# A change to a kernel

A Trainium2 kernel in raw Bass. Each change is traced through the code before it is run; then its result is given, and at the end why.

## The inputs

From the reference program:

~~~python
D_MODEL = 1024
BATCH = 1
SEQ = 256
DEPTH = 1
N_META = 16
D_MIX = D_MODEL
D_HYENA = D_MIX // 2
D_HGRN = D_MIX - D_HYENA
HYENA_ORDER = 2
SHORT_CONV = 3
FILTER_EMB = 33
FILTER_BANDS = (FILTER_EMB - 1) // 2
FILTER_HIDDEN = 64
DECAY_TARGET = 1e-2
FAST_DECAY_PCT = 0.3
SLOW_DECAY_PCT = 1.5
HGRN_HEAD_DIM = 128
HGRN_HEADS = D_HGRN // HGRN_HEAD_DIM
CHUNK = 64
N_GROUPS = 8
EXPERTS_PER_GROUP = 8
N_EXPERTS = N_GROUPS * EXPERTS_PER_GROUP
TOP_K = 2
D_EXPERT = D_MODEL // 2
MOE_BLOCK = 128
D_HYENA_PROJ = (HYENA_ORDER + 1) * D_HYENA
D_HGRN_PROJ = 5 * D_HGRN
D_IN_PROJ = D_HYENA_PROJ + D_HGRN_PROJ
EPS = 1e-6
DEPTH_2 = 2
N_MEM = 256
N_BRANCH = 5
BRANCH_WIDTH = D_MODEL // 2
N_HEADS = 4
HEAD_DIM = BRANCH_WIDTH // N_HEADS
SB_BLOCK = 128
GMLP_BLOCK = 128
GM_GROUPS = 4
CONV_WIDTH = 4
ROPE_BASE = 10000.0
_first_inputs = second_inputs
_narrow_inputs = second_inputs
_drawn_inputs = setup_inputs
def setup_inputs(seed=0):
    out = dict(first_inputs(seed))
    for name, value in second_inputs(seed + 1).items():
        if name != "x":
            out[name + "_2"] = value
    return out
def setup_inputs(seed=0):
    import zlib
    import numpy as np
    out = dict(_drawn_inputs(seed))
    spreads = {}
    factors = {'lb_bwd': 4.615,
     'b_fgate_2': 26.088,
     'hgrn_norm': 3.975,
     'filt_freq': 3.375,
     'hyena_norm': 2.772,
     'norm_ffn': 3.011}
    for name, (base, spread) in spreads.items():
        noise = np.random.default_rng([zlib.crc32(name.encode()), seed]).standard_normal(out[name].shape)
        drawn = base * np.exp(spread * noise) if base else spread * noise
        out[name] = jnp.asarray(drawn.astype(out[name].dtype))
    for name, factor in factors.items():
        out[name] = (out[name] * factor).astype(out[name].dtype)
    return out
~~~

## The kernel

This version passes the check below. Parts that the changes do not touch are left out, as marked.

~~~python
import math
from contextlib import ExitStack
import numpy as np
import concourse.bass as bass
from concourse import mybir
F32 = mybir.dt.float32
I32 = mybir.dt.int32
ALU = mybir.AluOpType
ACT = mybir.ActivationFunctionType
AX = mybir.AxisListType.X
P = 128
D = 1024
# ... lines 13 to 61 left out
HEAD_SUMS = ((4, 0), (4, 1), (2, 1), (6, 0))
# ... lines 63 to 71 left out
OUT_BANK = (2, 1, 0, 5, 0, 1, 0, 1)
# ... lines 73 to 92 left out
def shape_constants():
# ... lines 94 to 96 left out
    c.add("ones", np.ones((P, P)))
# ... lines 98 to 118 left out
    earlier = np.zeros((P, SEQ))
# ... lines 120 to 221 left out
def norm_sum(pe, ones, squares, n, out, done):
    for k in range(n):
        last = pe.matmul(out, ones, squares[:, k, :], start=(k == 0), stop=(k == n - 1))
# ... lines 225 to 228 left out
def build_program(nc, d, spot):
    with ExitStack() as ctx:
# ... lines 231 to 240 left out
        ps = ctx.enter_context(nc.psum_tensor("ps", [P, 8, 512], F32))
        lay = Layout(arena)
        n_const = sum(w for _, w in spot["shape"].values())
        const = lay.take(n_const)
        param1 = lay.take(sum(w for _, w in spot["first"].values()))
# ... lines 246 to 249 left out
        w_param2 = sum(w for _, w in spot["layer"].values())
# ... lines 251 to 259 left out
        ident, ones, eps = C("ident"), C("ones"), C("eps")
# ... lines 261 to 286 left out
        class Plan:
            def __init__(self, l, unit_base, job_base):
# ... lines 289 to 300 left out
                for _ in range(2):
# ... lines 302 to 330 left out
        n_lc = sum(w for _, w in spot["late"].values())
# ... lines 332 to 391 left out
        x_sum = [la.take(4, P) for _ in range(4)]
# ... lines 393 to 395 left out
        y_sum = [la.take(2, P) for _ in range(4)]
        u11, u21, u22 = (la.take(HALF) for _ in range(3))
# ... lines 398 to 403 left out
        def P2(l, name, i=0, rows=P, row=0):
            at, w = spot["layer"][name]
            return param2[row:row + rows, l * w_param2 + at + i:l * w_param2 + at + i + 1]
        def LC(name):
            at, w = spot["late"][name]
            return late[:, at:at + w]
        def job_done(eng, j):
            eng.wait_ge(sem("job"), j + 1)
        def evacuated(eng, j):
            if j >= 0:
                eng.wait_ge(sem(f"job_out{j % 2}"), j // 2 + 1)
        w3_in = [nc.alloc_semaphore(f"w3_in{i}") for i in range(6)]
        def bank_of(name, j):
            return (4 if name == "gm_v" else 0) + j % 2
        def unit_evacuated(eng, plan, name):
            last = 1 if name in ON_TOKENS else 3
            if plan.step[name] == 1:
                evacuated(eng, plan.job(name, last - 1))
            evacuated(eng, plan.job(name, last))
        def unit_slot(u):
            key = unit_key[u]
            return ring[:, SLOT2[key], :] if key < RING2 else ring[:, key, :] if key < RING - 1 else early[:, :]
        def layer_unit(sp, u):
            sp.dma_start(unit_slot(u), d["w_layers"][u]).then_inc(w3_in[unit_key[u]], 16)
        def unit_loaded(eng, u):
            eng.wait_ge(w3_in[unit_key[u]], 16 * unit_nth[u])
        def gate_blocks(plan, b):
            lo, hi = (unit_slot(plan.merge_unit + 3 * b + i).rearrange("p (k n) -> p k n", n=D) for i in range(2))
            return lo[:, :, 0:HALF], lo[:, :, HALF:D], hi[:, :, 0:HALF], hi[:, :, HALF:D]
        def up_blocks(plan, b):
            t = unit_slot(plan.merge_unit + 3 * b + 2).rearrange("p (k n) -> p k n", n=D)
            return t[:, 0:2, 0:HALF], t[:, 0:2, HALF:D], t[:, 2:4, 0:HALF], t[:, 2:4, HALF:D]
        def quarters(x):
            n = x.shape[1] // 2
            return x[:, 0:n, 0:P], x[:, n:2 * n, 0:P], x[:, 0:n, P:SEQ], x[:, n:2 * n, P:SEQ]
        branch_y = {4: ("xa_y", NH), 0: ("sb_y", NH), 1: ("ml_y", 1), 3: ("rt_y", 1), 2: ("gm_y", 1)}
        def layers_sync(sp):
            for plan in plans:
                l, names = plan.l, plan.merge_unit - plan.unit_base
                def used(gates, ups=0):
                    if gates > 0:
                        sp.wait_ge(sem("gate_prod"), 7 * NBR * l + gates)
                    if ups > 0:
                        sp.wait_ge(sem("up_prod"), 7 * NBR * l + ups)
                for i in range(names):
                    if l == 0 and i < RING2:
                        continue
                    if i >= RING2:
                        job_done(sp, plan.job_ends[i - RING2] - 1)
                    elif i == 0:
                        sp.wait_ge(sem("gate_prod"), 7 * NBR * l - 2)
                    else:
                        sp.wait_ge(sem("up_prod"), 7 * NBR * l)
                    layer_unit(sp, plan.unit_base + i)
                    if i == 8:
                        if l:
                            sp.wait_ge(sem("gate_prod"), 7 * NBR * l)
                        layer_unit(sp, plan.merge_unit + 1)
                job_done(sp, plan.job_ends[names - 3] - 1)
                layer_unit(sp, plan.merge_unit)
                job_done(sp, plan.job_ends[names - 2] - 1)
                layer_unit(sp, plan.merge_unit + 2)
                job_done(sp, plan.job_ends[names - 1] - 1)
                layer_unit(sp, plan.merge_unit + 5)
                sp.wait_ge(sem("rt_h"), NH * (l + 1))
                layer_unit(sp, plan.merge_unit + 4)
                sp.wait_ge(sem("rt_y"), l + 1)
                layer_unit(sp, plan.merge_unit + 3)
                for b in range(2, NBR):
                    used(7 * (b - 2) + 5)
                    layer_unit(sp, plan.merge_unit + 3 * b)
                    used(7 * (b - 1), 7 * (b - 1))
                    layer_unit(sp, plan.merge_unit + 3 * b + 1)
                    layer_unit(sp, plan.merge_unit + 3 * b + 2)
                used(7 * (NBR - 2) + 5)
                layer_unit(sp, plan.out_unit)
                used(7 * (NBR - 1))
                layer_unit(sp, plan.out_unit + 1)
            out = d["out"].rearrange("(k p) t -> p k t", p=P)
            for k in range(0, KD, 2):
# ... lines 484 to 489 stand in the diff
                def w(name, per, k):
                    pe.wait_ge(sem(name), l * per + k)
                def unit_in(u):
                    unit_loaded(pe, u)
                def strip(name, s, lhs=an):
                    u = plan.unit_at[name]
                    if s == 0:
                        unit_in(u)
                    t = unit_slot(u).rearrange("p (s k m) -> p s k m", s=4, k=KD)
                    j = job(name, s)
                    evacuated(pe, j - 2)
                    for k in range(KD):
                        if (name, s) == ("sb_q", 0):
                            w("pre_n", KD, k + 1)
                        last = pe.matmul(ps[:, j % 2, 0:SEQ], t[:, s, k, :], lhs[:, k, :], start=(k == 0), stop=(k == KD - 1))
                    last.then_inc(sem("job"), 1)
                def on_tokens(name, m, lhs=an):
                    u = plan.unit_at[name]
                    if m == 0:
                        unit_in(u)
                    t = unit_slot(u).rearrange("p (s k m) -> p s k m", s=4, k=KD)
                    j = job(name, m)
                    if name != "sb_v":
                        evacuated(pe, j - 2)
                    for k in range(KD):
                        last = pe.matmul(ps[:, bank_of(name, j), :], lhs[:, k, m * P:(m + 1) * P], t[:, :, k, :], start=(k == 0), stop=(k == KD - 1))
                    last.then_inc(sem("job"), 1)
# ... lines 517 to 522 stand in the diff
                    w("x_gain", KD, k + 1)
                    for m in range(2):
                        last = pe.matmul(ps[:, bank_of("gm_v", m), :], x_gain[:, k, m * P:(m + 1) * P], t[:, :, k, :], start=(k == 0), stop=(k == KD - 1))
                        if k == KD - 1:
                            last.then_inc(sem("job"), 1)
                w("pre_sum", 1, 1)
                last = pe.matmul(ps[:, 3, 0:SEQ], ones, an[:, 0, :], start=True, stop=True)
                if l == 0:
                    last = pe.matmul(ps[:, 3, SEQ:2 * SEQ], ones, post_sq[:, 0, :], start=True, stop=True)
                last.then_inc(sem("ss_pre"), 1)
                on_tokens("sb_v", 0, x_gain)
                w("pre_r", 1, 1)
                for m in range(2):
                    last = pe.matmul(ps[:, 2, m:m + 1], rstd[0:1, m * P:(m + 1) * P], ones[0:1, 0:1], start=True, stop=True)
                last.then_inc(sem("col_ps"), 1)
                on_tokens("sb_v", 1, x_gain)
                project("sb_q")
                project("sb_k")
                def causal_pair(out, lhs, rhs):
                    pe.matmul(out[:, 0:SEQ], lhs(0), rhs[:, 0:SEQ], start=True, stop=True)
                    return pe.matmul(out[:, SEQ:3 * P], lhs(1), rhs[:, P:SEQ], start=True, stop=True)
                def causal_sum(out, lhs, weights):
                    pe.matmul(out, lhs(0), weights[:, 0:SEQ], start=True, stop=False, skip_group_check=True)
                    return pe.matmul(out[:, P:SEQ], lhs(1), weights[:, SEQ:3 * P], start=False, stop=True, skip_group_check=True)
                def sb_logits(hd):
                    if hd >= 2:
                        w("sb_zc", NH, hd - 1)
                    causal_pair(ps[:, 2 + hd % 2, :], lambda kt: sb_k[:, hd, kt * P:(kt + 1) * P], sb_q[:, hd, :]).then_inc(sem("sz_ps"), 1)
                unit_evacuated(pe, plan, "sb_k")
                w("pre_col", 1, 1)
                sb_logits(0)
                w("gm_n", 1, 1)
                for g in range(4):
                    for nb in range(2):
                        last = pe.matmul(ps[:, 6 + g // 2, (g % 2) * SEQ + nb * P:(g % 2) * SEQ + (nb + 1) * P], gm_v[:, nb, g * P:(g + 1) * P],
                                         gm_ws[:, g, :], start=True, stop=True)
                last.then_inc(sem("gm_ps"), 1)
                unit_evacuated(pe, plan, "sb_v")
                w("gm_mix", 4, 4)
                for hd in range(NH):
                    if hd + 1 < NH:
                        sb_logits(hd + 1)
                    strip("sb_z", hd)
                    w("sb_sp", NH, hd + 1)
                    bank = ps[:, 4 + hd % 2, :]
                    pe.matmul(bank[:, 0:3 * P], C("notbefore"), sb_sp, start=True, stop=False, skip_group_check=True)
                    pe.matmul(bank[:, P:SEQ], ones, sb_sp[:, SEQ:3 * P], start=False, stop=True, skip_group_check=True).then_inc(sem("sr_ps"), 1)
                    strip("xa_q", hd)
                    w("sb_e", NH, hd + 1)
                    if hd >= 2:
                        w("sb_y", NH, hd - 1)
                    causal_sum(ps[:, 6 + hd % 2, 0:SEQ], lambda kt: sb_v[:, kt, hd * P:(hd + 1) * P], sb_w).then_inc(sem("so_ps"), 1)
                mk, mv = (mem_k1, mem_v1) if l else (mem_k0, mem_v0)
                def xa_logits(hd):
                    if hd >= 2:
                        w("xa_e", 2 * NH, 2 * hd - 2)
                    for st in range(2):
                        last = pe.matmul(ps[:, 2 + hd % 2, st * SEQ:(st + 1) * SEQ], xa_q[:, hd, st * P:(st + 1) * P], mk[:, hd, :], start=True, stop=True)
                    last.then_inc(sem("xl_ps"), 1)
                unit_evacuated(pe, plan, "xa_q")
                w("sb_y", NH, NH)
                xa_logits(0)
                project("xa_z")
                for hd in range(NH):
                    if hd + 1 < NH:
                        xa_logits(hd + 1)
                    strip("ml_q", hd)
                    w("xa_p", NH, hd + 1)
                    if hd >= 2:
                        w("xa_t", NH, hd - 1)
                    for st in range(2):
                        for mt in range(2):
                            last = pe.transpose(ps[:, 4 + hd % 2, mt * SEQ + st * P:mt * SEQ + (st + 1) * P],
                                                xa_l[:, hd % 2, st, mt * P:(mt + 1) * P], ident)
                    last.then_inc(sem("xt_ps"), 1)
                    strip("ml_k", hd)
                    w("xa_t", NH, hd + 1)
                    if hd >= 2:
                        w("xa_y", NH, hd - 1)
                    for mt in range(2):
# ... lines 603 to 632 left out
                for hd in range(NH):
# ... lines 634 to 640 left out
                    causal_sum(ps[:, 4 + hd % 2, SEQ:2 * SEQ], lambda kt: ones, ml_w[:, hd % 2, :]).then_inc(sem("mo_ps"), 1)
# ... lines 642 to 672 left out
                def product(bank, lhs, rhs, first, done):
                    n = lhs.shape[1]
                    for k in range(n):
                        last = pe.matmul(ps[:, bank, :], lhs[:, k, :], rhs[:, k, :], start=(first and k == 0), stop=(k == n - 1), skip_group_check=True)
                    last.then_inc(sem(done), 1)
                def turn(tt, half, bank):
                    for c in range(4):
                        at = half * HALF + c * P
                        last = pe.transpose(ps[:, bank, c * P:(c + 1) * P], merged[:, tt, at:at + P], ident)
# ... lines 682 to 753 left out
                def out_rows(i, rows):
                    t = unit_slot(plan.out_unit + i // 4).rearrange("p (s k m) -> p s k m", s=4, k=KD)
                    bank, first, ends = OUT_BANK[i], rows[0] in (0, 4) and (i >= 4 or rows[0] == 4), rows[-1] == KD - 1 if i >= 4 else rows[-1] == 3
                    for k in rows:
                        last = pe.matmul(ps[:, bank, 0:SEQ], t[:, i % 4, k, :], turned[:, k, :], start=(first and k == rows[0]),
# ... lines 759 to 779 left out
                pe.matmul(ps[:, 2, 0:SEQ], ones, post_sq[:, 0, :], start=True, stop=False)
                w("post_sq", KD, KD)
                pe.matmul(ps[:, 2, 0:SEQ], ones, post_sq[:, KD - 1, :], start=False, stop=True).then_inc(sem("ss_post"), 1)
        def layers_act(act):
# ... lines 784 to 786 left out
            for plan in plans:
# ... lines 788 to 838 left out
                def sb_softplus(hd):
# ... lines 840 to 846 left out
                    act.activation(sb_sp, sb_sp, ACT.Ln, bias=ones[:, 0:1]).then_inc(sem("sb_ln"), 1)
# ... lines 848 to 877 left out
                link(act.activation(wide_flat, wide_flat, ACT.Ln, bias=ones[:, 0:1]))
# ... lines 879 to 882 left out
                act.activation(ml_g[0:4, 2, :], ml_g[0:4, 2, :], ACT.Ln, bias=ones[0:4, 0:1]).then_inc(sem("mg_l"), 1)
# ... lines 884 to 935 left out
                def sigmoid(b, i, tile):
                    w("gate_m", Q, 4 * b + i + 1)
                    link(act.activation(tile, tile, ACT.Ln, bias=ones[:, 0:1]))
                    act.activation(tile, tile, ACT.Exp, scale=-1.0).then_inc(sem("gate_r"), 1)
                def turn(i, tt, half, bank):
                    w("turn_ps", 4, i + 1)
                    act.copy(turned[:, 4 * half:4 * half + 4, tt * P:(tt + 1) * P], ps[:, bank, :].rearrange("p (c t) -> p c t", t=P)).then_inc(sem("turned"), 1)
# ... lines 943 to 987 left out
        def layers_dve(dve):
            vc = Chain(dve, sem("dve_layer_chain"))
            link, tick = vc.link, vc.tick
            link(dve.tensor_scalar(mean_of, ones, 1.0 / P, None, ALU.mult))
            for plan in plans:
# ... lines 993 to 1225 left out
                def add_product(b, i, tile, bank, product, copied, done):
                    w(product, G, 7 * b + (2, 4, 7)[i])
                    w(copied, U, 3 * b + (1, 3, 2)[i])
                    dve.tensor_tensor(tile, ps[:, bank, :], tile, ALU.add).then_inc(sem(done), 1)
# ... lines 1230 to 1319 left out
        vt = [m1.take(HALF) for _ in range(NCH - 1)]
# ... lines 1321 to 1333 left out
        f_rel, f_cum, f_q, f_kk = (m5.take(2, T) for _ in range(4))
# ... lines 1335 to 1387 left out
        def _(sp):
# ... lines 1389 to 1481 left out
        def _(pe):
# ... lines 1483 to 1535 left out
            for o in range(2):
                bank = [spectrum_bank(o, i) for i in range(5)]
                for i in range(4):
                    if o == 1 and i >= 1:
                        pe.wait_ge(sem("odd_part"), 1) if i == 2 else pe.wait_ge(sem("spectrum"), 2 if i == 1 else 4)
                    pe.matmul(ps[:, bank[i], :], basis[:, i, :], filt[:, i % 2, 2 * (i // 2) + o, :], start=True, stop=False)
                for i in range(4):
                    last = pe.matmul(ps[:, bank[i], :], tail_basis[32 * i:32 * i + 32, :], filt[32 * i:32 * i + 32, 2, 2 * (i // 2) + o, :],
# ... lines 1544 to 1547 left out
                for tt in range(3):
                    rows = P if tt < 2 else 32
                    for i, sine in enumerate((0, 1, 1, 0)):
                        last = pe.matmul(ps[32 * i:32 * i + 32, bank[4], :], rest_basis[0:rows, sine, tt, :],
# ... lines 1552 to 1612 left out
            def head_sum(hd):
                bank, half = HEAD_SUMS[hd]
                pe.wait_ge(sem("sq_head"), hd + 1)
                pe.matmul(ps[:, bank, half * SEQ:(half + 1) * SEQ], ones, head_sq[:, hd, :], start=True, stop=True).then_inc(sem("ss_head"), 1)
# ... lines 1617 to 1624 left out
            for it in range(2 * NH):
# ... lines 1626 to 1646 left out
                if it == 2 * NH - 1:
                    pe.wait_ge(sem("sq_hy"), 1)
                    norm_sum(pe, ones, hyena_sq, 4, ps[:, 2, 0:SEQ], sem("ss_hy"))
# ... lines 1650 to 1699 left out
            def token_squares():
                pe.wait_ge(sem("sum_ffn"), 1)
                pe.wait_ge(sem("sq_ffn"), KD)
                for i, squares in enumerate((token_sq, out_sq[:, KD - 1, :])):
                    for tt in range(2):
                        last = pe.matmul(ps[:, 7, tt:tt + 1], squares[:, tt * P:(tt + 1) * P], ones[:, 0:1],
                                         start=(i == 0 and tt == 0), stop=(i == 1), skip_group_check=True)
                last.then_inc(sem("ss_ffn"), 1)
            def tokens_turned():
                for n, bank in enumerate((3, 6, 4, 5)):
                    tt, half = n % 2, n // 2
                    for c in range(4):
                        last = pe.transpose(ps[:, bank, c * P:(c + 1) * P], an[:, 4 * half + c, tt * P:(tt + 1) * P], ident)
                    last.then_inc(sem("xn_ps"), 1)
            pe.wait_ge(sem("sum_mem"), 1)
            pe.matmul(ps[:, 7, 0:SEQ], ones, mem_sq[0][:, 0, :], start=True, stop=True).then_inc(sem("ss_mem"), 1)
# ... lines 1716 to 1745 left out
            pe.matmul(ps[:, 7, NE:2 * NE], ones, chosen[:, 0, :], start=True, stop=False)
            pe.matmul(ps[:, 7, NE:2 * NE], C("before"), chosen[:, 1, :], start=False, stop=True)
            pe.matmul(ps[:, 7, 2 * NE:3 * NE], ones, chosen[:, 0, :], start=True, stop=False)
            pe.matmul(ps[:, 7, 2 * NE:3 * NE], ones, chosen[:, 1, :], start=False, stop=True).then_inc(sem("slots_ps"), 1)
# ... lines 1750 to 1755 left out
                last.then_inc(sem("scatter_ps"), 1)
            def expert_weights(it, v, first, tail):
                s = FIRST_SLOT.get(v) if first else (v + 2) % RING
                if tail and v in (9, 11):
                    pe.wait_ge(sem("tail9" if v == 9 else "tail11_0"), 16)
                elif not first:
                    pe.wait_ge(sem(f"w2_in{s // 2 * 2}"), it * 32 + (v // RING + 1) * 16)
                elif v == 3:
                    pe.wait_ge(sem("spot_in"), 16)
                    return spot_w
                elif v == 11:
                    pe.wait_ge(sem("early_in"), 16)
                    pe.sem_inc(sem("w2_in0"), 16)
                    return early[:, :]
                else:
                    pe.wait_ge(sem(f"w2_in{s}"), 32 if v >= 7 else 16)
                return ring[:, s, :]
            def expert_group(it, mem_job=None, tail=False):
                if mem_job == 0:
                    pe.wait_ge(sem("xn"), 4)
                    pe.wait_ge(sem("first_hot"), 1)
                else:
                    pe.wait_ge(sem("onehot"), it + 1)
                    pe.wait_ge(sem("scattered"), 4 * it)
                for k in range(KD):
                    for tt in range(2):
                        last = pe.matmul(ps[:, 4 + k // 4, (k % 4) * P:(k % 4 + 1) * P], xn[:, tt, k * P:(k + 1) * P],
                                         onehot[:, tt, :], start=(tt == 0), stop=(tt == 1))
                last.then_inc(sem("gather_ps"), 1)
                if mem_job == 0:
                    pe.wait_ge(sem("onehot"), 1)
                for tt in range(2):
                    last = pe.transpose(ps[:, 7, tt * P:(tt + 1) * P], weighted[:, tt, :], ident)
                last.then_inc(sem("back_ps"), 1)
                for v in range(8):
                    if v in (0, 2):
                        pe.wait_ge(sem("xg"), 2 * it + 1 + v // 2)
                    w = expert_weights(it, v, mem_job == 0, tail).rearrange("p (k e n) -> p k e n", k=2, n=FE)
                    for k in range(2):
                        for e in range(GRP):
                            last = pe.matmul(ps[CAP * e:CAP * (e + 1), v // 4, :], xg[:, (v % 4) * 2 + k, CAP * e:CAP * (e + 1)],
                                             w[:, k, e, :], start=(v % 4 == 0 and k == 0), stop=(v % 4 == 3 and k == 1))
                    last.then_inc(sem("unit_free"), 1)
                    if v == 3 and mem_job == 0:
                        pe.sem_inc(sem("mem_ps"), 1)
                    elif v == 3 and mem_job is not None:
                        l, n = mem_job // (NH + 2), mem_job % (NH + 2)
                        pe.wait_ge(sem(f"in_mem_w{n // NH}"), 16 * (l + 1))
                        pe.wait_ge(sem(f"mem_t{l}"), KD)
                        tokens = an if l else mem_t0
                        t = mem_w[n // NH].rearrange("p (s k m) -> p s k m", s=4, k=KD)
                        for k in range(KD):
                            if n < NH:
                                last = pe.matmul(ps[:, 6, 0:SEQ], t[:, n, k, :], tokens[:, k, :], start=(k == 0), stop=(k == KD - 1))
                            else:
                                m = n - NH
                                last = pe.matmul(ps[:, 6, :], tokens[:, k, m * P:(m + 1) * P], t[:, :, k, :], start=(k == 0), stop=(k == KD - 1))
                        last.then_inc(sem("mem_ps"), 1)
                pe.wait_ge(sem("mid"), it + 1)
                if mem_job is not None:
                    pe.wait_ge(sem("mem_kv"), mem_job + 1)
                for c in range(FE // P):
                    last = pe.transpose(ps[:, 6, c * P:(c + 1) * P], mid[:, c * P:(c + 1) * P], ident)
                last.then_inc(sem("mid_ps"), 1)
                pe.wait_ge(sem("mid_t"), it + 1)
                for v in range(8, 12):
                    if v > 8:
                        scatter(it, v - 9)
                    w = expert_weights(it, v, mem_job == 0, tail).rearrange("p (c e n) -> p c e n", c=4, n=SEQ)
                    q = v - 8
                    for c in range(4):
                        if tail and v == 11 and c == 2:
                            pe.wait_ge(sem("tail11_1"), 16)
                        for e in range(GRP):
                            last = pe.matmul(ps[CAP * e:CAP * (e + 1), 2 + q % 2, 0:SEQ], mid_t[:, c, CAP * e:CAP * (e + 1)],
                                             w[:, c, e, :], start=(c == 0), stop=(c == 3))
                    last.then_inc(sem("unit_free"), 1)
                scatter(it, 3)
            for it in range(PEELED):
                expert_group(it, it)
            pe.wait_ge(sem("rounds"), 1)
            more_rounds = pe.value_load(rounds[0:1, 0:1], min_val=0, max_val=SEQ // CAP - 1)
# ... lines 1838 to 1843 stand in the diff
            act.preload_act_table_set(LN_EXP)
            for k in range(KD):
                if k % 4 == 0:
                    act.wait_ge(sem(f"in_h{k // 4}"), 16)
                act.activation(a[:, k, :], h[:, k, :], ACT.Square).then_inc(sem("squares"), 1)
            act.wait_ge(sem("ss_mix"), 1)
            norm_rstd(act, ac, rstd, ps[:, 3, 0:T], D, eps_early, sem("rstd_mix"))
            act.wait_ge(sem("hid_arg"), 1)
            act.activation(hid, hid, ACT.Sin).then_inc(sem("hid_act"), 1)
            def log_forget(it):
                hd, bwd, b = it // 2, it % 2, it % 2
                act.activation(f_rel[:, b, :], hg[:, 4 + 4 * bwd + hd, :], ACT.Ln, bias=lb[:, bwd, 0, hd:hd + 1],
                               scale=lb[:, bwd, 1, hd:hd + 1]).then_inc(sem("log_f"), 1)
            def scan_exp(it):
                b = it % 2
                act.wait_ge(sem("cum"), it + 1)
                act.activation(f_q[:, b, :], f_rel[:, b, :], ACT.Exp).then_inc(sem("scan_exp"), 1)
                act.activation(f_kk[:, b, :], f_rel[:, b, :], ACT.Exp, scale=-1.0).then_inc(sem("scan_exp"), 1)
                act.activation(decay[:, b, :], decay[:, b, :], ACT.Exp).then_inc(sem("scan_exp"), 1)
            def conv_stage(n):
                o, part = n // 8, n % 8 - 1
                if part in (0, 1):
                    act.wait_ge(sem("uf_ps"), 3 * o + part + 1)
                    if o:
                        act.wait_ge(sem("conv_ps"), 4)
                    act.copy(uf[:, 1, part, :], ps[:, FOLD_BANK[part][1], :]).then_inc(sem("odd_in"), 1)
            act.wait_ge(sem("hid_arg"), 2)
            act.activation(hid, hid, ACT.Sin).then_inc(sem("hid_act"), 1)
            act.wait_ge(sem("in_const"), 16)
            for n in range(RAW, WOVEN + 1):
                j = strip_of(n)
                if n == 20:
                    act.wait_ge(sem("strip_out0"), 7)
                    log_forget(0)
                if n == 21:
                    scan_exp(0)
                if n == LEAD:
                    for o in range(2):
                        act.wait_ge(sem("spectrum_ps"), 2 * o + 1)
                        for part in range(2):
                            act.copy(spectra[:, 1, 2 * o + part, :], ps[:, spectrum_bank(o, 2 * part + 1), :]).then_inc(sem("odd_part"), 1)
                        act.wait_ge(sem("spectrum_ps"), 2 * o + 2)
                        act.copy(spectra[:, 2, 2 * o, :], ps[:, spectrum_bank(o, 4), :]).then_inc(sem("spectrum_rest"), 1)
                    act.wait_ge(sem("rope_arg"), 2)
                    act.activation(xr(rope), xr(rope), ACT.Sin).then_inc(sem("rope"), 1)
                    act.preload_act_table_set(LN_EXP)
                    act.wait_ge(sem("lb_diff"), 1)
                    act.activation(lb[:, :, 0, :], lb[:, :, 0, :], ACT.Exp).then_inc(sem("lb_exp"), 1)
                act.wait_ge(sem("strip"), n + 1)
                if n == WOVEN:
                    act.wait_ge(sem("convolved"), 5)
                    act.copy(padded[:, j % 4, 1:T + 1], ps[:, 3, 0:T]).then_inc(sem("late_out"), 1)
                elif j < HY:
                    act.wait_ge(sem("convolved"), j - 3)
                    act.copy(padded[:, j % 4, 1:T + 1], strip_at(n)).then_inc(sem(f"strip_out{n % 2}"), 1)
                elif 24 <= j < 28:
                    act.copy(hg[:, j - HY, :], strip_at(n)).then_inc(sem(f"strip_out{n % 2}"), 1)
                else:
                    act.activation(sig[:, n % 2, :], strip_at(n), ACT.Exp, scale=-1.0).then_inc(sem("strip_exp"), 1)
                if n >= LEAD and n % 2:
                    conv_stage((n - LEAD) // 2)
            for c in range(NCH):
                act.wait_ge(sem("vt_ps"), c + 1)
                act.copy(vt[c][0:CHH, :], ps[0:CHH, VT_BANK[c], :]).then_inc(sem("vt"), 1)
            def head_squares(hd):
                act.wait_ge(sem("head"), hd + 1)
                act.activation(head_sq[:, hd, :], hg[:, 4 + hd, META:T], ACT.Square).then_inc(sem("sq_head"), 1)
            def head_rstd(hd):
                act.wait_ge(sem("ss_head"), hd + 1)
                bank, half = HEAD_SUMS[hd]
                norm_rstd(act, ac, head_sq[:, hd, :], ps[:, bank, half * SEQ:(half + 1) * SEQ], P, eps, sem("rstd_head"))
            def between(it, i):
                kind, n = BETWEEN[2 * it + i]
                if kind == "conv":
                    conv_stage(n)
                if kind != "strip":
                    return
                j = strip_of(n)
                act.wait_ge(sem("strip"), n + 1)
                if j < HY:
# ... lines 1924 to 1979 left out
            for n, bank in enumerate((3, 6, 4, 5)):
                tt, half = n % 2, n // 2
                act.wait_ge(sem("xn_ps"), n + 1)
                act.activation(xn[:, tt, half * 512:(half + 1) * 512], ps[:, bank, :], ACT.Copy, scale=tok_col[:, tt:tt + 1]).then_inc(sem("xn"), 1)
# ... lines 1984 to 2010 left out
        def _(dve):
# ... lines 2012 to 2392 left out
                        dve.wait_ge(sem("scatter_ps"), it * 4 + q + 1)
                        dve.tensor_tensor(x_tok[:, 2 * q:2 * q + 2, :], x_tok[:, 2 * q:2 * q + 2, :], ps[:, 4 + q, :].rearrange("p (k t) -> p k t", k=2),
                                          ALU.add).then_inc(sem("scattered"), 1)
# ... lines 2396 to 2401 left out
                    dve.wait_ge(sem("scattered"), it * 4 + 4)
# ... lines 2403 to 2409 left out
        with nc.Block() as block:
            @block.sync
            def _(sp):
                layers_sync(sp)
            @block.tensor
            def _(pe):
                layers_pe(pe)
            @block.scalar
            def _(act):
                layers_act(act)
            @block.vector
            def _(dve):
# ... lines 2422 to 2502 left out
~~~

## The check

Each version is built for the chip and then run in the instruction-level simulator with its race detector on. The run must end, and the outputs must be finite and agree with the reference within bounds. A version can fail by a data race, a semaphore race, a deadlock, NaN or inf, wrong values, a read of memory that it has not written, or a refusal by the build. The simulator fills memory that was never written with NaN and refuses most reads of bytes that still belong to an earlier tile. The race detector takes semaphore waits and drains, with what follows from them, as order. Queue order serves between TensorE's matmuls and transposes, except in the row-tile case below; on another engine it does not order a compute instruction's write after an earlier compute instruction's read, whatever the distance. It also counts as data races, when nothing orders them, two engines on one PSUM bank and 32-partition quadrant, reads included; two matmuls from different row tiles of one tiling mode into one bank and quadrant; and two Pool instructions in which different Q7 cores both read or both write the same 16 partitions, the cores being counted from each operand's start partition. A wait on an engine's compute instruction covers its earlier compute instructions. Most reads of SBUF or PSUM bytes last written under another tensor's name are refused, padding included.

## Change 1, to the kernel above

~~~diff
--- before.py
+++ after.py
@@ -484,6 +484,9 @@
                 sp.wait_ge(sem("x_out"), ((LAYERS - 1) * KD + k) // 2 + 1)
                 sp.dma_start(out[:, k:k + 2, :], x_tok[:, k:k + 2, :]).then_inc(sem("out"), 16)
             sp.wait_ge(sem("out"), 16 * KD // 2)
+        def hold_clock(pe, bank, n):
+            for _ in range(n):
+                pe.matmul(ps[:, bank, 0:P], ones, ones, start=True, stop=True)
         def layers_pe(pe):
             for plan in plans:
                 l, job = plan.l, plan.job
@@ -517,6 +520,7 @@
                 def project(name, lhs=an):
                     for i in range(2 if name in ON_TOKENS else 4):
                         (on_tokens if name in ON_TOKENS else strip)(name, i, lhs)
+                hold_clock(pe, 7, 12 if l else 6)
                 unit_in(plan.unit_at["gm_v"])
                 t = unit_slot(plan.unit_at["gm_v"]).rearrange("p (s k m) -> p s k m", s=4, k=KD)
                 for k in range(KD):
@@ -1838,6 +1842,7 @@
             with pe.Fori(PEELED, more_rounds * NGRP + NGRP - 1) as it:
                 expert_group(it)
             expert_group(pe.snap(more_rounds * NGRP + NGRP - 1), tail=True)
+            hold_clock(pe, 0, 4)
         @block.scalar
         def _(act):
             ac = Chain(act, sem("act_chain"))
~~~

### Trace

1. Hunks.
   - Hunk 1 defines `hold_clock(pe, bank, n)`: n matmuls into `ps[:, bank, 0:P]` (512 bytes per partition, all 128 partitions), both operands `ones`, no semaphore.
   - Hunk 2 calls it at the head of each layer, bank 7: 6 matmuls for l = 0, 12 for l = 1, before `unit_in(plan.unit_at["gm_v"])`.
   - Hunk 3 calls it on bank 0, 4 matmuls, after the tail `expert_group`.

2. Operand legality. `ones` is the 128×128 F32 constant from `c.add("ones", np.ones((P, P)))`. Stationary and moving operands are both SBUF, K = 128, M = 128, N = 128. The output is 128 fp32 columns inside one 2 KiB bank. The name is bound before both callers, and `ones` is still read in the layers by the `pre_sum` matmul and by `mean_of`, so its bytes are live and written. TensorE reading one tile on both ports is only reads.

3. Hunk 3, bank 0: who read it last? In the tail group, v = 0..3 write bank 0 and v = 4..7 write bank 1 (`v // 4`). PE then executes `pe.wait_ge(sem("mid"), it + 1)`. The producer of `mid` is left out, but `mid` is the product of those two accumulations, and the next group's v = 0 rewrites bank 0 with only that wait behind it. After it, PE writes banks 6, 2, 3 and, through the scatter, 4 to 7. Bank 0 has no further visible writer, so no later reader has fresh data to fetch. The four matmuls land after the last read.

4. Could hunk 3 destroy something the layers read? Bank 0 in the layers is filled by `strip` with `start=(k == 0)`, bank `j % 2`, and readers wait for `job`, incremented on a later PE matmul. Matmuls complete in program order according to the Trainium skill's TensorE page, so that increment also covers the four dummies.

5. Hunk 2, l = 0, bank 7: the tail's `scatter(it, 3)` wrote bank 7, and DVE reads `ps[:, 4 + q, :]` with q = 3, incrementing `scattered`. Is that read finished before the dummies? They carry no wait. The DVE stream ends its group with `dve.wait_ge(sem("scattered"), it * 4 + 4)`, and the layers are a separate `with nc.Block() as block:`. The order from one Block to the next is not printed. In the former code the first PE bank written in the layers was 4, behind `w("x_gain", KD, k + 1)`, which would have been sufficient by itself. The new matmuls therefore rely on the Block end joining the engines. This is the weakest place; no printed line shows the join absent, and phase-to-phase reuse of memory suggests it is present.

6. Hunk 2, l = 1, bank 7: which readers of layer 0 could be late?
   - `causal_sum` writes bank `6 + hd % 2`; `w("sb_y", NH, NH)` follows before `xa_logits(0)`.
   - `gm_ps` in banks 6 and 7 is closed by `w("gm_mix", 4, 4)`.
   - Merge products use banks in lines left out. Their readers feed `merged`, which `turn` transposes; ACT copies to `turned`; `out_rows` multiplies `turned`. Finishing the output rows implies those reads are done.
   - `OUT_BANK = (2, 1, 0, 5, 0, 1, 0, 1)` never names 7, and the visible final post sum is bank 2.
   
   So late readers at the layer turn sit in banks 0, 1, 2, 5, none of them bank 7.

7. Accumulation state. Each dummy has `start=True`, clearing the bits of all of bank 7. Is a group open there? At l = 0 the scatter has ended; at l = 1 nothing visible is open. The next visible writes, `gm_ps` at `6 + g // 2` for g = 2, 3, all use `start=True, stop=True` on disjoint 128-column pieces. No dummy value of 128 survives into a read: g = 2 rewrites columns 0 to 255. The gm reader waits for `gm_ps`, which comes after the dummies in PE order.

8. Row tiles. The dummies use all 128 rows. The one-row matmul `rstd[0:1, ...]` goes to bank 2, so no row-tile pair meets in bank 7. In bank 0 the neighbours also contract over the full partitions.

9. Semaphores and progress. No increment or wait is added, so counts of `job`, `unit_free` and `ss_pre` are unchanged, and no cycle can form. `Fori` is closed before hunk 3, so no loop-held value is disturbed. SBUF use does not grow.

10. Weighing. The riskiest access is the l = 0 write of bank 7 against DVE's last scatter read; the Block boundary is what closes it, an inference since it is not printed. If it did not order them, a PSUM data race would come first. Bank 7 at l = 1 rests on the `turned` chain. The forecast is a pass.

Verdict before the run: it passes the check (chance of passing: 78 in 100).

### Result

The version passed the check. It also gave the right result on a Trainium2 chip.

## Why change 1 passed

A near version failed with a data race:

~~~text
PsumBankConflict: PSUM bank conflict (core 0): DVE READ(ps) and the earlier PE WRITE(ps) both use PSUM bank 7, partitions 0-31, and nothing orders them: the earlier instruction is PE instruction #3345 and engine DVE is only synchronized with PE instructions through #3341.
Prior Instruction I-3963 :  PE Matmult out=[dt.float32@ps_set+3584:[[4096, 128], [1, 128]]] in=[dt.float32@arena_set+128:[[28300, 128], [1, 128]], dt.float32@arena_set+128:[[28300, 128], [1, 128]]] start_tensor_calc=True stop_tensor_calc=True tile_size=(128, 128) tile_position=(0, 0) 
[cut]
~~~

From that version to this one:

~~~diff
--- before.py
+++ after.py
@@ -485,7 +485,7 @@
                 sp.dma_start(out[:, k:k + 2, :], x_tok[:, k:k + 2, :]).then_inc(sem("out"), 16)
             sp.wait_ge(sem("out"), 16 * KD // 2)
-        def hold_clock(pe, n):
+        def hold_clock(pe, bank, n):
             for _ in range(n):
-                pe.matmul(ps[:, 7, 0:P], ones, ones, start=True, stop=True)
+                pe.matmul(ps[:, bank, 0:P], ones, ones, start=True, stop=True)
         def layers_pe(pe):
             for plan in plans:
@@ -521,5 +521,5 @@
                     for i in range(2 if name in ON_TOKENS else 4):
                         (on_tokens if name in ON_TOKENS else strip)(name, i, lhs)
-                hold_clock(pe, 12 if l else 6)
+                hold_clock(pe, 7, 12 if l else 6)
                 unit_in(plan.unit_at["gm_v"])
                 t = unit_slot(plan.unit_at["gm_v"]).rearrange("p (s k m) -> p s k m", s=4, k=KD)
@@ -1843,5 +1843,5 @@
                 expert_group(it)
             expert_group(pe.snap(more_rounds * NGRP + NGRP - 1), tail=True)
-            hold_clock(pe, 4)
+            hold_clock(pe, 0, 4)
         @block.scalar
         def _(act):
~~~

The riskiest place is the end of the expert phase. `scatter(it, 3)` leaves its result in bank 7, and DVE reads it with `ps[:, 4 + q, :]` at q = 3 after waiting for `scatter_ps`. The four new matmuls follow at once on PE, and no wait holds them until that read is over. `hold_clock(pe, 0, 4)` keeps them out of that bank.

The near version used `ps[:, 7, 0:P]` there. Its message shows a write at `ps_set+3584`, and 7 × 512 = 3584. DVE is synchronized only through #3341, while the write is #3345. The gap of four fits the last of the four matmuls, and the read is likely the q = 3 scatter add. By the check's rule, two engines on one bank and quadrant need an order, overlapping bytes or not.

Bank 0 was last filled by v = 0 to 3. PE passed `pe.wait_ge(sem("mid"), it + 1)` afterwards, before the down projection. That the reads of bank 0 lie behind `mid` is likely, its lines being left out.

The layer-head matmuls stay in bank 7 in both versions. At l = 0 they are in a separate `nc.Block()`, and the clean run shows that they are ordered after the scatter reads.

The trace in hindsight. Step 3 decided it: bank 0 has no late reader at the tail, behind the `mid` wait. One clause of it is false: the next group's v = 0 does not rewrite bank 0 with only the `mid` wait behind it, since PE also waits there for `mid_t`, `onehot`, `scattered` and `xg`. That reuse is therefore no evidence that `mid` alone closes the bank 0 reads. Step 4 is incomplete: besides `strip`, in the visible lines bank 0 can be filled by `on_tokens` through `bank_of`, and by `out_rows` through `OUT_BANK`; those fills start at k = 0 or by the `first` flag. Steps 3, 5 and 6 rested on left-out lines: the producers of `mid` and `x_gain`, the Block boundary, and the merge banks. The clean run settles, for the checker, that bank 7 is ordered at both layer heads and bank 0 at the tail. It does not show which unseen line orders them. Step 5 named the bank 7 scatter read but considered it only for the layer-head call; the near version shows the same read was the danger at the tail.

To carry over. When filler matmuls with no wait are added after a phase, list which PSUM banks another engine may still be reading, and choose one whose last reader is already behind a wait that PE has passed.
